# A change to a kernel

A Trainium2 kernel in raw Bass. Each change is traced through the code before it is run; then its result is given, and at the end why.

## The inputs

From the reference program:

~~~python
D_MODEL = 1024
BATCH = 1
SEQ = 2048
DEPTH = 1
DEC_BATCH = 1
DEC_SEQ = 64
PAST_LEN = 1024
CHUNK = 64
D_CONV = 1024
CONV_W = 31
N_HEADS = 16
N_KV_HEADS = 4
HEAD_DIM = 64
GROUP = N_HEADS // N_KV_HEADS
D_ATTN = N_HEADS * HEAD_DIM
IDX_HEADS = 8
IDX_DIM = 64
TOPK_MAX = 256
N_BUCKETS = 32
MAX_DIST = 128
Q_BLOCK = 128
EPS = 1e-6
SPLITS = (2 * D_CONV, D_CONV, D_ATTN, N_KV_HEADS * HEAD_DIM, N_KV_HEADS * HEAD_DIM, D_ATTN,
          IDX_HEADS * IDX_DIM, IDX_DIM, IDX_HEADS, 2 * D_MODEL)
D_IN = 2 * D_CONV + D_CONV + 2 * D_ATTN + 2 * N_KV_HEADS * HEAD_DIM + IDX_HEADS * IDX_DIM + IDX_DIM + IDX_HEADS + 2 * D_MODEL
kernel_name = 'hybrid_conformer_dsa_stream_step'
_drawn_inputs = setup_inputs
def setup_inputs(seed: int = 0) -> dict:
    key = jax.random.key(seed)
    ks = jax.random.split(key, 22)
    def n(k, shape, s):
        return jax.random.normal(k, shape, jnp.float32) * s
    return {
        'x_prompt': n(ks[0], (BATCH, SEQ, D_MODEL), 1.0),
        'x_sample': n(ks[1], (DEC_BATCH, DEC_SEQ, D_MODEL), 1.0),
        'c_prompt': n(ks[2], (BATCH, D_MODEL), 1.0),
        'c_sample': n(ks[3], (DEC_BATCH, D_MODEL), 1.0),
        'cache_k': n(ks[4], (DEPTH, DEC_BATCH, PAST_LEN, N_KV_HEADS, HEAD_DIM), 1.0),
        'cache_v': n(ks[5], (DEPTH, DEC_BATCH, PAST_LEN, N_KV_HEADS, HEAD_DIM), 1.0),
        'cache_kidx': n(ks[6], (DEPTH, DEC_BATCH, PAST_LEN, IDX_DIM), 1.0),
        'state_conv': n(ks[7], (DEPTH, DEC_BATCH, CONV_W - 1, D_CONV), 0.5),
        'rel_bias': n(ks[8], (N_BUCKETS, N_HEADS), 0.5),
        'ada_w': n(ks[9], (DEPTH, D_MODEL, 3 * D_MODEL), D_MODEL ** -0.5),
        'ada_b': n(ks[10], (DEPTH, 3 * D_MODEL), 0.02),
        'norm_pre': 1.0 + n(ks[11], (DEPTH, D_MODEL), 0.05),
        'norm_post': 1.0 + n(ks[12], (DEPTH, D_MODEL), 0.05),
        'w_in': n(ks[13], (DEPTH, D_MODEL, D_IN), D_MODEL ** -0.5),
        'conv_w': n(ks[14], (DEPTH, CONV_W, D_CONV), CONV_W ** -0.5),
        'conv_b': n(ks[15], (DEPTH, D_CONV), 0.02),
        'conv_ln_g': 1.0 + n(ks[16], (DEPTH, D_CONV), 0.05),
        'conv_ln_b': n(ks[17], (DEPTH, D_CONV), 0.02),
        'w_conv_out': n(ks[18], (DEPTH, D_CONV, D_MODEL), D_CONV ** -0.5),
        'w_attn_out': n(ks[19], (DEPTH, D_ATTN, D_MODEL), D_ATTN ** -0.5),
        'w_out': n(ks[20], (DEPTH, D_MODEL, D_MODEL), D_MODEL ** -0.5),
    }
def setup_inputs(seed=0):
    import zlib
    import numpy as np
    out = dict(_drawn_inputs(seed))
    spreads = {}
    factors = {'conv_b': 3.937, 'conv_ln_b': 5.993}
    for name, (base, spread) in spreads.items():
        noise = np.random.default_rng([zlib.crc32(name.encode()), seed]).standard_normal(out[name].shape)
        drawn = base * np.exp(spread * noise) if base else spread * noise
        out[name] = __import__('jax').numpy.asarray(drawn.astype(out[name].dtype))
    for name, factor in factors.items():
        out[name] = (out[name] * factor).astype(out[name].dtype)
    return out
~~~

## The kernel

This version passes the check below. Parts that the changes do not touch are left out, as marked.

~~~python
import math
from contextlib import ExitStack
import numpy as np
import concourse.bass as bass
from concourse import mybir
F32 = mybir.dt.float32
F32R = mybir.dt.float32r
BF16 = mybir.dt.bfloat16
F16 = mybir.dt.float16
I32 = mybir.dt.int32
ALU = mybir.AluOpType
ACT = mybir.ActivationFunctionType
AX = mybir.AxisListType
ds = bass.ds
P = 128
D = 1024
KC = D // P
SEQ, DEC, PAST = 2048, 64, 1024
T = SEQ + DEC
NT = SEQ // P
CHUNK = 64
CONV_W = 31
STATE = CONV_W - 1
HEADS, KV, HD = 16, 4, 64
GROUP = HEADS // KV
# ... lines 26 to 28 left out
EPS = 1e-6
KEYS = SEQ + PAST + DEC
SKEYS = PAST + DEC
# ... lines 32 to 39 left out
ROWW = 2 * KV * HD + HD + IH
UPAD = STATE + SEQ + STATE + DEC
YW = UPAD - STATE
NEAR = 2 * P
BROW = NEAR + P - 1
NEG = -1e30
LOWEST = -3.0e38
MASKPAD = 64
KPAD = KEYS + MASKPAD
W = T // 2
R_CONV, R_GPRE, R_GPOST, R_LNG, R_LNB, R_CONVB, R_ADAB, R_C, R_STATE = 0, 31, 32, 33, 34, 35, 36, 39, 41
# ... lines 51 to 61 left out
    half = NB // 2
# ... lines 63 to 72 left out
class Memory:
    def __init__(self, nc, ctx):
        self.nc, self.ctx = nc, ctx
        sb = lambda n, s, d=F32: ctx.enter_context(nc.sbuf_tensor(n, s, d))
        self.ident = sb("ident", [P, P])
        self.mean_ones = sb("mean_ones", [P, P])
# ... lines 79 to 86 left out
        self.psum = [ctx.enter_context(nc.psum_tensor(f"psum{i}", [P, 2048], F32)) for i in range(2)]
# ... lines 88 to 91 left out
        ctx.enter_context(nc.sbuf_tensor("arena", [P, size // 4 - 16], F32))
        self.end = self.base + size - 64
    def bank(self, n):
        return self.psum[n // 4][:, (n % 4) * 512:(n % 4 + 1) * 512]
# ... lines 96 to 100 left out
        def sem(name):
            held.append(self.nc.alloc_semaphore(name=prefix + name))
            return held[-1]
# ... lines 104 to 107 left out
    def layout(self, name, parts, at=None):
        at, out = self.base if at is None else at, []
        self.at = {}
        for k, (shape, dt) in enumerate(parts):
            size = int(np.prod(shape[1:])) * mybir.dt.size(dt)
            self.at[f"{name}{k}"] = at
            out.append(self.nc.alloc_sbuf_tensor_at(f"{name}{k}", shape, dt, offset=at))
            at += (size + 63) // 64 * 64
        assert at <= self.end, (name, at - self.end)
        return out
def setup_stage(nc, mem, x, w, scr):
    with ExitStack() as ctx:
        sem = mem.signals(ctx, "setup_")
        NA, AB = 6, 3
        parts = mem.layout("su", [
            ([P, NT + 1, D], F32), ([P, KC, ROWW], F32R), ([P, KC, ROWW], F32R), ([NROWS, D], F32)]
            + [([P, KC, 512], F32)] * AB + [([P, KC, KV * HD], F32), ([P, KC, HD], F32),
            ([P, 2, PAST], F32), ([HD, PAST], F32), ([NB, 2 * BROW], F32), ([NB, HEADS], F32), ([HEADS, 2, BROW], F32),
            ([P, KC, 2], F32), ([P, NT + 1], F32), ([P, NT + 1], F32), ([P, KC, ROWW // 4], F32), ([2, NA * 512], F32)])
# ... lines 127 to 132 left out
        s_ident, s_vt, s_vecs, s_silu = sem("ident"), sem("vt"), sem("vecs"), sem("silu")
# ... lines 134 to 138 left out
        block = ctx.enter_context(nc.Block())
# ... lines 140 to 268 left out
            def columns(j):
                pe.wait_ge(s_mrow, j + 1)
                for f in range(4 * j, 4 * j + 4):
                    last = nc.tensor.transpose(mem.bank(2)[:, 2 * f:2 * f + 2], mrow[:, f * P:(f + 1) * P], mem.ident[0:2, 0:2])
                last.then_inc(s_mt, 1)
# ... lines 274 to 303 left out
def row_stage(nc, mem, x, out, scr, xall, whi, wlo):
    with ExitStack() as ctx:
        sem = lambda n: ctx.enter_context(nc.semaphore("row_" + n))
        parts = mem.layout("rw", [([P, NT + 1, D], F32), ([P, KC, ROWW], F32R), ([P, KC, ROWW], F32R)]
                           + [([P, D], F32)] * 2 + [([P, KC, P], F32)] * 2 + [([P, KC, P], F32R)] * 4
                           + [([P, ROWW], F32)] * 2 + [([P, 3, P], F32)] * 2)
# ... lines 310 to 312 left out
        s_out = [sem("out0"), sem("out1")]
# ... lines 314 to 318 left out
        NTL = NT + 1
# ... lines 320 to 322 left out
        block = ctx.enter_context(nc.Block())
# ... lines 324 to 343 left out
        def _(pool):
            for t in range(NTL):
                pool.wait_ge(s_hi, t + 1)
                nc.gpsimd.tensor_tensor(hlo[t % 2][:], h[t % 2][:], hhi[t % 2][:].bitcast(F32), ALU.subtract).then_inc(s_lo, 1)
# ... lines 348 to 437 left out
            def columns(t):
                b = t % 2
                n = P if t < NT else DEC
                to = slice(t * P, t * P + n) if t < NT else slice(SEQ + PAST, KEYS)
                sp.wait_ge(s_kte, 2 * (t + 1))
                sp.dma_start(scr["k"].rearrange("(c p) t -> p c t", p=P)[:, :, to], kt[b][:, 0:2, 0:n]).then_inc(s_out[b], 16)
                sp.dma_start(scr["ki"][:, to], kt[b][0:HD, 2, 0:n]).then_inc(s_out[b], 16)
# ... lines 445 to 459 left out
        for _, steps in sections:
            self.first.append(self.first[-1] + steps)
    def run(self, engine, body, ahead=None, behind=None):
# ... lines 463 to 473 left out
        self.nc, self.raw, self.whi, self.wlo, self.psum = nc, raw, whi, wlo, psum
# ... lines 475 to 506 left out
def score_stage(nc, mem, w, scr):
    offs = score_offset(NT)
    with ExitStack() as ctx:
        sem = lambda n: ctx.enter_context(nc.semaphore("qi_" + n))
        parts = mem.layout("qi", [([P, offs + SKEYS], F32)])
# ... lines 512 to 518 left out
        psum = [thirds(mem.psum[b][:, 0:1536], 512) for b in range(2)]
# ... lines 520 to 523 left out
        block = ctx.enter_context(nc.Block())
        @block.sync
        def _(sp):
            for half in range(2):
                for k, part in enumerate(("hhi", "hlo")):
                    sp.dma_start(act_of[half][k][:].bitcast(F32), scr[part][:, :, half * W:(half + 1) * W]).then_inc(s_act[half], 16)
        @block.gpsimd
        def _(pool):
            for n in range(8):
                pr.load(pool, n % 2, n // 2, w_in[:, :, C_QI + (n % 4) * P:C_QI + (n % 4 + 1) * P])
                pr.cast(pool, n % 2, n // 2)
        @block.tensor
        def _(pe):
            for n in range(8):
                half = n // 4
                if n % 4 == 0:
                    pe.wait_ge(s_act[half], 32)
                pr.product(pe, n % 2, n // 2, *act_of[half])
        @block.scalar
        def _(act):
            nc.scalar.preload_act_table(ACT.Copy)
            for n in range(8):
                b, half = n % 2, n // 4
                act.wait_ge(pr.s_mm, n + 1)
                if n >= 2:
                    act.wait_ge(s_store[b], 16 * (n // 2))
                nc.scalar.copy(thirds(stage[b], W // 3), psum[b][:, :, 0:W // 3]).then_inc(pr.s_read, 1)
                act.wait_ge(pr.s_read, n + 1)
                act.dma_start(scr["qi"][(n % 4) * P:(n % 4 + 1) * P, half * W:(half + 1) * W], stage[b][:]).then_inc(s_store[b], 16)
            for b in range(2):
                act.wait_ge(s_store[b], 16 * 4)
    with ExitStack() as ctx:
        sem = lambda n: ctx.enter_context(nc.semaphore("sc_" + n))
# ... lines 557 to 564 left out
        block = ctx.enter_context(nc.Block())
        @block.sync
        def _(sp):
            for half in range(2):
                sp.dma_start(ki_raw[half * HD:(half + 1) * HD, :], scr["ki"]).then_inc(s_ki, 16)
            for n, t in enumerate(tiles):
                b = n % 2
                q = P if t < NT else DEC
                if n >= 2:
                    sp.wait_ge(s_lo, n - 1)
                if t == NT:
                    sp.wait_ge(s_pad, 1)
                for half in range(2):
                    sp.dma_start(qraw[b][half * HD:(half + 1) * HD, :, 0:q],
                                 scr["qi"].rearrange("(h d) t -> d h t", d=HD)[:, :, t * P:t * P + q]).then_inc(s_q[b], 16)
        @block.gpsimd
        def _(pool):
            for n, t in enumerate(tiles):
                b = n % 2
                if t == NT:
                    pool.wait_ge(s_lo, n - 1)
                    nc.gpsimd.memset(qraw[b][:, :, DEC:P], 0.0).then_inc(s_pad, 1)
                    pool.wait_ge(s_pad, 1)
                pool.wait_ge(s_q[b], 32 * (n // 2 + 1))
                if n >= 2:
                    pool.wait_ge(s_mm, IH * (n - 1))
                nc.gpsimd.tensor_copy(qhi[b][:], qraw[b][:]).then_inc(s_hi, 1)
                pool.wait_ge(s_hi, n + 1)
                nc.gpsimd.tensor_tensor(qlo[b][:], qraw[b][:], qhi[b][:].bitcast(F32), ALU.subtract).then_inc(s_lo, 1)
# ... lines 594 to 616 left out
        def _(pe):
            pe.wait_ge(s_kis, 2)
            count = 0
            for n, t in enumerate(tiles):
                key0, width = keys_of(t)
                pe.wait_ge(s_lo, n + 1)
                for h in range(IH):
                    if count >= 2:
                        pe.wait_ge(s_relu, count - 1)
                    dst = mem.psum[count % 2]
                    for at, m in widths(0, width):
                        nc.tensor.matmul(dst[:, at:at + m], qhi[n % 2][:, h, :], ki[:, key0 + at:key0 + at + m], start=True, stop=False)
                        last = nc.tensor.matmul(dst[:, at:at + m], qlo[n % 2][:, h, :], ki[:, key0 + at:key0 + at + m], start=False, stop=True)
                    last.then_inc(s_mm, 1)
                    count += 1
        @block.scalar
        def _(act):
            nc.scalar.preload_act_table(ACT.Relu)
            count = 0
            for t in tiles:
                _, width = keys_of(t)
                for h in range(IH):
                    act.wait_ge(s_mm, count + 1)
                    if count >= 2:
                        act.wait_ge(s_acc, count - 1)
                    nc.scalar.activation(relu[count % 2][:, 0:width], mem.psum[count % 2][:, 0:width], ACT.Relu).then_inc(s_relu, 1)
                    count += 1
    return scores, kept
class Chain:
    def __init__(self, engine, sem, done=0):
        self.engine, self.sem, self.done = engine, sem, done
    def after(self, instruction):
        instruction.then_inc(self.sem, 1)
        self.done += 1
        self.engine.wait_ge(self.sem, self.done)
class Search:
    SCALAR = (15, 12, 14, 11, NT)
# ... lines 654 to 661 left out
def count_signs(nc, act, search, scores, r, junks, cells, s_cand, s_sign):
    act.wait_ge(s_cand, r + 1)
    done = len(search.SCALAR) * r
    for k, t in enumerate(search.SCALAR):
        j = search.column[t]
        if done + k >= 2:
            act.wait_ge(s_sign, done + k - 1)
        nc.scalar.activation(junks[(done + k) % 2][:, 0:keys_of(t)[1]], part_of(scores, t), ACT.Sign,
                             bias=cells["candidate"][:, j:j + 1].bitcast(F32), scale=-1.0, accum_out=cells["count"][:, j:j + 1]).then_inc(s_sign, 1)
def select_keys(nc, dve, search, s_chain, s_cand, s_sign, scores, masks, cells, junk, equal, rank):
# ... lines 672 to 682 left out
    def reach(tiles, threshold, compare=ALU.is_lt):
        done = chain.done
        for k, t in enumerate(tiles):
            j = search.column[t]
            if k >= 2:
                dve.wait_ge(s_chain, done + k - 1)
            nc.vector.tensor_scalar(junks[k % 2][:, 0:keys_of(t)[1]], part_of(scores, t), threshold[:, j:j + 1].bitcast(F32), None,
                                    compare, ALU.add, accum_out=count[:, j:j + 1]).then_inc(s_chain, 1)
        chain.done += len(tiles)
        dve.wait_ge(s_chain, chain.done)
    def decide(r):
        dve.wait_ge(s_sign, len(search.SCALAR) * (r + 1))
        chain.after(nc.vector.tensor_tensor(short[:], count[:], goal[:], ALU.is_gt))
        if r == 0:
            chain.after(nc.vector.tensor_scalar(flip[:], short[:], -1.0, None, ALU.mult))
            nc.vector.tensor_tensor(candidate[:], flip[:], bit[:].to_broadcast([P, NT - 1]), ALU.bitwise_xor).then_inc(s_cand, 1)
# ... lines 699 to 728 left out
        width = keys_of(t)[1]
# ... lines 730 to 734 left out
        width = keys_of(t)[1]
# ... lines 736 to 746 left out
def gate_stage(nc, mem, w, scr, scores, kept):
    total = score_offset(NT) + SKEYS
    search = Search()
    with ExitStack() as ctx:
        sem = mem.signals(ctx, "gate_")
        ntk = NT - 1
        parts = mem.layout("gt", [([P, total], F32)] + [([P, KC, P], F32)] * 2
# ... lines 754 to 763 left out
        UW, YH = STATE + SEQ + STATE + DEC - W, SEQ + STATE + DEC - W
        (masks, *conv) = mem.layout("cv", [([P, total + MASKPAD], BF16)] + [([P, UW], F32)] * 4 + [([P, YH], F32)] * 4)
        u, y = conv[0:4], conv[4:8]
        psum = [thirds(mem.psum[b][:, 0:1536], 512) for b in range(2)]
        pr = Products(nc, sem, raw, whi, wlo, psum, mem.ones)
# ... lines 769 to 784 left out
        u_done = [sum(1 for p in pairs[:m] if p[1] == "u") for m in range(len(pairs) + 1)]
        o_done = [m - u_done[m] for m in range(len(pairs) + 1)]
        TAPS = 2 * (CONV_W + 1)
        block = ctx.enter_context(nc.Block())
        def weights(kind, i, b):
            first, steps = kinds[kind][0:2]
            if kind == "u":
                first, at = first + (1 - b) * D, i * P
# ... lines 793 to 796 left out
        def _(sp):
            def conv_load(k):
                half, c = k // 4, 2 * (k % 4)
                for c, e in ((c, 2 * (k % 2)), (c + 1, 2 * (k % 2) + 1)):
                    rows = scr["u"][c * P:(c + 1) * P, :]
                    if half == 0:
                        sp.dma_start(u[e][:, STATE:STATE + W], rows[:, 0:W]).then_inc(s_uload[k % 2], 16)
                    else:
                        sp.dma_start(u[e][:, 0:STATE + SEQ - W], rows[:, W - STATE:SEQ]).then_inc(s_uload[k % 2], 16)
                        sp.dma_start(u[e][:, UW - DEC:UW], rows[:, SEQ:T]).then_inc(s_uload[k % 2], 16)
            def conv_store(k):
                half, c = k // 4, 2 * (k % 4)
                sp.wait_ge(s_tap, TAPS * (k + 1))
                for c, e in ((c, 2 * (k % 2)), (c + 1, 2 * (k % 2) + 1)):
                    to = scr["y"][c * P:(c + 1) * P, :]
                    to, of = (to[:, 0:W], y[e][:, 0:W]) if half == 0 else (to[:, W:YW], y[e][:])
                    sp.dma_start(to, of).then_inc(s_ystore[k % 2], 16)
            sp.wait_ge(pr.s_mm, 6)
            sp.wait_ge(mem.s_bias, 16)
            for k, name in enumerate(("bias", "biasT")):
                to = scr[name][:, 0:P * BROW].rearrange("h (q r) -> h q r", q=P)
                sp.dma_start(to, scr["rows"][:, k * BROW:(k + 1) * BROW].unsqueeze(1).to_broadcast([HEADS, P, BROW])).then_inc(mem.s_bias, 16)
# ... lines 819 to 832 left out
        def _(pool):
# ... lines 834 to 837 left out
            def gated(m):
# ... lines 839 to 842 left out
                nc.gpsimd.tensor_tensor(ustage[:], stage[e][:], stage[e + 1][:], ALU.mult).then_inc(s_u, 1)
# ... lines 844 to 854 left out
        def _(pe):
            def block_of(m, b, split, first=False, last=False):
# ... lines 857 to 862 left out
                for c in range(KC):
                    if first:
                        pe.wait_ge(s_act[c], 32)
                    for k, (wt, a) in enumerate(((whi, ahi), (whi, alo), (wlo, ahi))):
                        for j in range(3):
                            ins = nc.tensor.matmul(psum[b][:, j, 0:W // 3], wt[b][:, c, :], a[:, c, j * (W // 3):(j + 1) * (W // 3)],
                                                   start=(c == 0 and k == 0), stop=(c == KC - 1 and k == 2))
                    if last and c < KC - 1:
                        ins.then_inc(s_chunk, 1)
                ins.then_inc(pr.s_mm, 1)
# ... lines 873 to 885 left out
        def _(act):
            def evict(m, b):
                half, kind, i = pairs[m]
                _, _, func, scale, dest = kinds[kind]
                act.wait_ge(pr.s_mm, 2 * m + b + 1)
                if kind == "u":
# ... lines 892 to 896 left out
                    nc.scalar.activation(thirds(at, W // 3), psum[b][:, :, 0:W // 3], ACT.Copy if b else func).then_inc(pr.s_read, 1)
# ... lines 898 to 902 left out
                nc.scalar.activation(thirds(stage[b], W // 3), psum[b][:, :, 0:W // 3], func, scale=scale).then_inc(pr.s_read, 1)
                act.wait_ge(pr.s_read, 2 * m + b + 1)
                to = scr[dest][(2 * i + b) * P:(2 * i + b + 1) * P, half * W:(half + 1) * W]
                act.dma_start(to, stage[b][:]).then_inc(s_store[b], 16)
# ... lines 907 to 910 left out
            def keep(n):
                if n < BLOCKS:
                    act.wait_ge(pr.s_split, n + 1)
                    for k, part in enumerate((whi, wlo)):
                        act.dma_start(scr["ws"][n, k], part[n % 2][:].rearrange("p c f -> p (c f)").bitcast(F32)).then_inc(s_wst[n % 2], 16)
            def fetch(n):
                if BLOCKS <= n < 2 * BLOCKS:
# ... lines 918 to 921 left out
                    for k, part in enumerate((whi, wlo)):
# ... lines 923 to 934 left out
            for m, (half, kind, i) in enumerate(pairs):
                if i == 0 and kind in ("u", "gc"):
                    nc.scalar.preload_act_table(kinds[kind][2])
# ... lines 938 to 955 left out
        def _(dve):
            select_keys(nc, dve, search, s_chain, s_cand, s_sign, scores, masks, cells, junk, equal, rank)
            for b in range(4):
                last = nc.vector.memset(u[b][:, 0:STATE], 0.0)
            last.then_inc(s_clear, 1)
            def gated(m):
                e = 2 * (m % 2)
                dve.wait_ge(pr.s_read, 2 * (m + 1))
                dve.wait_ge(s_ustore, 16 * u_done[m])
                nc.vector.tensor_tensor(ustage[:], stage[e][:], stage[e + 1][:], ALU.mult).then_inc(s_u, 1)
            dve.wait_ge(pr.s_split, BLOCKS)
            gated_at = {52 + 17 * j: half_pairs + j for j in range(KC)}
            step = 0
            for k in range(8):
                half = k // 4
                width = W if half == 0 else YH
                both = [(2 * (k % 4) + e, u[2 * (k % 2) + e], y[2 * (k % 2) + e]) for e in range(2)]
                base = TAPS * k
                dve.wait_ge(s_uload[k % 2], 32 * (k // 2 + 1) if half == 0 else 64 + 64 * (k // 2 - 1))
                for c, mine, _ in both:
                    if half:
                        ins = nc.vector.tensor_copy(mine[:, UW - DEC - STATE:UW - DEC], mem.vecs[:, c, R_STATE:R_STATE + STATE])
                    else:
                        ins = nc.vector.memset(mine[:, 0:STATE], 0.0)
                    ins.then_inc(s_tap, 1)
                dve.wait_ge(s_tap, base + 2)
                if k >= 2:
                    dve.wait_ge(s_ystore[k % 2], 32 * (k // 2))
                for k_ in range(CONV_W):
                    for e, (c, mine, to) in enumerate(both):
                        tap = mem.vecs[:, c, R_CONV + k_:R_CONV + k_ + 1]
                        if k_ == 0:
                            ins = nc.vector.tensor_scalar(to[:, 0:width], mine[:, 0:width], tap, mem.vecs[:, c, R_CONVB:R_CONVB + 1],
                                                          ALU.mult, ALU.add)
                        else:
                            dve.wait_ge(s_tap, base + 2 * k_ + e + 1)
                            ins = nc.vector.scalar_tensor_tensor(to[:, 0:width], mine[:, k_:k_ + width], tap, to[:, 0:width], ALU.mult, ALU.add)
                        ins.then_inc(s_tap, 1)
                        if step in gated_at:
                            gated(gated_at[step])
                        step += 1
                dve.wait_ge(s_tap, base + TAPS)
    return masks
def norm_stage(nc, mem, out, scr):
# ... lines 1000 to 1087 stand in the diff
                width = chunks[n][2]
                act.wait_ge(s_diff, n + 1)
# ... lines 1090 to 1104 stand in the diff
                for c in range(KC):
# ... lines 1106 to 1141 stand in the diff
                width = chunks[n][2]
                mine = y[n % YB][:, :, 0:width]
# ... lines 1144 to 1159 stand in the diff
class AttentionPlan:
    LAG = 2
    MOST = 4
    TILES = [t for k in range(NT // 2) for t in (k, NT - 1 - k)] + [NT]
    def __init__(self):
        self.units = [(g, t) for g in range(KV) for t in self.TILES]
        self.blocks = [-(-keys_of(t)[1] // P) for _, t in self.units]
        self.first, self.pairs = [], []
        for u, n in enumerate(self.blocks):
            self.first.append(len(self.pairs))
            self.pairs += [(u, list(range(b, min(b + 2, n)))) for b in range(0, n, 2)]
        self.last = self.first[1:] + [len(self.pairs)]
        self.last = [n - 1 for n in self.last]
        items = [(u, h, c) for u in range(len(self.units)) for h in range(GROUP) for c in range(len(self.chunks(u)))]
        latest, step, room = [], None, 0
        for u, h, c in reversed(items):
            due = self.first[u] - 3
            if step is None or due < step:
                step, room = due, self.MOST
            elif room == 0:
                step, room = step - 1, self.MOST
            room -= 1
            latest.append(step)
        latest.reverse()
        self.begin = latest[0] - 2
        placed, step, count = [], self.begin, 0
        for item, by in zip(items, latest):
            u = item[0]
            opens = max(self.last[u - 3] + 1, min(self.last[u - 3] + 3, self.first[u] - 7)) if u >= 3 else self.begin
            while step < opens or (step < by and count >= (3 if step % 3 == 0 else 2)):
                step, count = step + 1, 0
            assert step <= self.first[u] - 3
            placed.append((step,) + item)
            count += 1
        self.end = len(self.pairs) + self.LAG + 4
        self.steps = range(self.begin, self.end)
        self.chunks_at = {s: [x[1:] for x in placed if x[0] == s] for s in self.steps}
        done = [max(x[0] for x in placed if x[1] == u) for u in range(len(self.units))]
        at = lambda when: {s: [u for u, w in enumerate(when) if w == s] for s in self.steps}
        self.negate_at = at(done)
        self.shift_at = at([s + 1 for s in done])
# ... lines 1201 to 1214 left out
    def queries(self, u):
        return P if self.units[u][1] < NT else DEC
    def near(self, u):
        width = keys_of(self.units[u][1])[1]
        if self.units[u][1] == NT:
            return 448, P + DEC, 0
        n = min(NEAR, width)
        return min(512, width), n, NEAR - n
    def chunks(self, u):
        width = keys_of(self.units[u][1])[1]
        last = self.near(u)[0]
# ... lines 1226 to 1233 left out
def attention_stage(nc, mem, x, out, scr, masks):
    total = score_offset(NT) + SKEYS
    plan = AttentionPlan()
    units, pairs = plan.units, plan.pairs
    NTL = NT + 1
    VB = (SEQ + PAST) // P + 1
    GW = GROUP * HD
    VW = HD + 1
    Q4 = GROUP * P
    with ExitStack() as ctx:
        sem = lambda n: ctx.enter_context(nc.semaphore("att_" + n))
        parts = mem.layout("at", [([P, total + MASKPAD], BF16)]
# ... lines 1246 to 1260 left out
        masks_, kst, k2, vst, vraw = parts[0], parts[1:3], parts[3:5], parts[5:7], parts[7]
        bias, bth, btl = parts[8:10], parts[10:12], parts[12:14]
        qraw, qhi, q2 = parts[14:16], parts[16:19], parts[19:22]
        prob, phi = parts[22:25], parts[25:28]
        near, junk = parts[28:30], parts[30:32]
        accs, orow = parts[32:34], parts[34:36]
        ga, astage = parts[36:39], parts[39:41]
        zs, ident4, ident_r = parts[41:43], parts[43], parts[44]
        mx, neg, rinv = parts[45:48]
        plo = [nc.alloc_sbuf_tensor_at(f"at_plo{i}", [P, 2, 512], F32R, offset=mem.at[f"at{22 + i}"]) for i in range(3)]
        ktmp = nc.alloc_sbuf_tensor_at("at_ktmp", [P, KPAD // 2], F32R, offset=mem.at["at7"])
        st = [mem.psum[0][:, k * 1024:(k + 1) * 1024].rearrange("p (b n) -> p b n", b=2) for k in range(2)]
        acc, zbank, ring = mem.bank(4), mem.bank(5), [mem.bank(6), mem.bank(7)]
        s_v, s_k, s_b = sem("v"), sem("k"), sem("b")
        s_q, s_ga, s_st = [sem("q0"), sem("q1")], [sem(f"ga{i}") for i in range(3)], [sem("st0"), sem("st1")]
        s_set, s_vst, s_ktmp, s_kst, s_bias, s_query, s_near = (sem(n) for n in ("set", "vst", "ktmp", "kst", "bias", "query", "near"))
# ... lines 1277 to 1279 left out
        low = slice(HD, P)
        s_k2, s_pad = sem("k2"), sem("pad")
        ktmp0 = nc.alloc_sbuf_tensor_at("at_ktmp0", [P, KPAD], F32R, offset=mem.at["at22"])
        block = ctx.enter_context(nc.Block())
        def bank(key):
            return ring[plan.slot[key] % 2]
# ... lines 1286 to 1289 left out
        def _(sp):
            def group(g):
                cols = slice(g * HD, (g + 1) * HD)
# ... lines 1293 to 1295 left out
                if g >= 2:
                    end = NTL * (g - 1) - 1
                    sp.wait_ge(s_S, plan.last[end] + 1)
                    sp.wait_ge(s_near, GROUP * (end + 1))
# ... lines 1300 to 1305 left out
                sp.dma_start(vraw[0:DEC, VB - 1, :], out["v_sample"][:, cols]).then_inc(s_v, 16)
                heads = slice(g * GROUP, (g + 1) * GROUP)
                if g == 0:
                    sp.wait_ge(mem.s_bias, 48)
                sp.dma_start(bias[g % 2][:], scr["bias"][heads, P - 1:P - 1 + P * (BROW - 1)]
# ... lines 1311 to 1331 left out
            def store(u):
# ... lines 1333 to 1335 left out
                sp.dma_start(scr["a"][g * GW:(g + 1) * GW, t * P:t * P + n].rearrange("(c p) t -> p c t", p=P),
                             astage[u % 2][:, :, 0:n]).then_inc(s_st[u % 2], 16)
# ... lines 1338 to 1347 left out
            for b in range(2):
                sp.wait_ge(s_st[b], 16 * (len(units) // 2))
        @block.gpsimd
        def _(pool):
# ... lines 1352 to 1354 left out
            def group_values(g):
                b = g % 2
                pool.wait_ge(s_near, GROUP * (NTL * (g - 1) + 9 if g else 1))
                nc.gpsimd.memset(vraw[DEC:P, VB - 1, :], 0.0).then_inc(s_vst, 1)
# ... lines 1359 to 1397 left out
            def nears(u):
# ... lines 1399 to 1402 left out
                for h in range(GROUP):
                    e = GROUP * u + h
                    if e >= 2:
                        before = (u, h - 2) if h >= 2 else (u - 1, h + 2)
                        pool.wait_ge(s_ring, plan.slot[("max",) + before + (len(plan.chunks(before[0])) - 1,)] + 1)
                    if width > n:
                        nc.gpsimd.tensor_copy(near[e % 2][:, 0:width - n], masks[:, o:o + width - n])
                    nc.gpsimd.tensor_tensor(near[e % 2][:, width - n:width], bias[g % 2][:, h, c0:c0 + n],
                                            masks[:, o + width - n:o + width], ALU.add).then_inc(s_near, 1)
# ... lines 1412 to 1423 left out
        def _(pe):
            def scores(j, k):
                u, mine = pairs[j]
# ... lines 1427 to 1452 left out
            def values(j, k):
                u, mine = pairs[j]
# ... lines 1455 to 1465 left out
                end = b == plan.blocks[u] - 1
# ... lines 1467 to 1503 left out
            def columns(u):
                n = plan.queries(u)
                ring_free(("cols", u))
                pe.wait_ge(s_ring, plan.slot[("rows", u)] + 1)
                for c in range(2):
                    last = nc.tensor.transpose(bank(("cols", u))[:, c * n:(c + 1) * n], orow[u % 2][0:n, c * P:(c + 1) * P], mem.ident[0:n, 0:n])
                last.then_inc(s_rp, 1)
# ... lines 1511 to 1531 left out
        def _(act):
# ... lines 1533 to 1539 left out
            for s in plan.steps:
                j = plan.pair(s)
                if j is not None:
                    u, mine = pairs[j]
                    n = GROUP * plan.queries(u)
                    src = st[j % 2][:, 0:len(mine), 0:n]
# ... lines 1546 to 1563 left out
        def _(dve):
# ... lines 1565 to 1609 left out
            def rows(u):
                n = plan.queries(u)
                src = bank(("rows", u))[0:n, 0:GROUP * (VW + 1)].rearrange("p (h d) -> p h d", h=GROUP)
# ... lines 1613 to 1622 left out
            def columns(u):
                n = plan.queries(u)
                dve.wait_ge(s_rp, plan.slot[("cols", u)] + 1)
                dve.wait_ge(s_ga[u % 3], 16 * (u // 3 + 1))
                if u >= 2:
                    dve.wait_ge(s_st[u % 2], 16 * (u // 2))
                nc.vector.tensor_tensor(astage[u % 2][:, :, 0:n], bank(("cols", u))[:, 0:2 * n].rearrange("p (c q) -> p c q", c=2),
                                        ga[u % 3][:, :, 0:n], ALU.mult).then_inc(s_gate, 1)
                dve.wait_ge(s_gate, u + 1)
                nc.vector.memset(rinv[:, u % 2, :], 1.0).then_inc(s_ring, 1)
            for s in plan.steps:
# ... lines 1634 to 1638 left out
                if j is not None:
                    u, mine = pairs[j]
# ... lines 1641 to 1648 left out
def branch_stage(nc, mem, w, scr):
    STEPS = KC // 2
    runs = [(half, branch) for half in range(2) for branch in range(2)]
    source, weight = ("c", "a"), ("w_conv_out", "w_attn_out")
    with ExitStack() as ctx:
        sem = lambda n: ctx.enter_context(nc.semaphore("br_" + n))
        parts = mem.layout("br", [([P, KC, W], F32R)] * 4 + [([P, KC, P], F32)] * 2 + [([P, KC, P], F32R)] * 4
# ... lines 1656 to 1659 left out
        psum = [thirds(mem.psum[b][:, 0:1536], 512) for b in range(2)]
# ... lines 1661 to 1665 left out
        block = ctx.enter_context(nc.Block())
        @block.sync
        def _(sp):
            def moving(r):
                t0, n = runs[r][0] * W, W
                if r >= 2:
                    sp.wait_ge(pr.s_mm, KC * (r - 1))
                sp.dma_start(acts[r % 2][1][:, :, 0:n].bitcast(F32),
                             scr[source[runs[r][1]]].rearrange("(c p) t -> p c t", p=P)[:, :, t0:t0 + n]).then_inc(s_load[r % 2], 16)
            def step(r, i, before):
                src = w[weight[runs[r][1]]][0].rearrange("(c p) (i g f) -> p c i g f", p=P, g=2, f=P)
                for b in range(2):
                    pr.load(sp, b, before, src[:, :, ds(i, 1), b, :].rearrange("p c i f -> p (c i) f"))
                if not is_later(i) and r + 1 < len(runs):
                    moving(r + 1)
            moving(0)
            sections.run(sp, step)
# ... lines 1683 to 1710 left out
            def step(r, i, before):
                for b in range(2):
                    pr.split(pool, b, before)
                    if is_later(i):
                        store(r, i - 1, b, before - 1)
                    elif r:
                        store(r - 1, STEPS - 1, b, before - 1)
# ... lines 1718 to 1723 left out
        def _(pe):
            def step(r, i, before):
                if not is_later(i):
                    pe.wait_ge(s_acts, 2 * KC * (r + 1))
                for b in range(2):
                    pr.product(pe, b, before, *acts[r % 2])
            sections.run(pe, step)
# ... lines 1731 to 1759 left out
def output_stage(nc, mem, x, w, out, scr):
    with ExitStack() as ctx:
        sem = lambda n: ctx.enter_context(nc.semaphore("out_" + n))
        parts = mem.layout("ou", [([P, KC, D], F32R)] * 2 + [([P, 2, D], F32)] + [([P, KC, P], F32R)] * 4 + [([P, D], F32)] * 4
                           + [([P, 2], F32)] * 4 + [([P, KC, D], F32)])
        whi, wlo, gain = parts[0:3]
        mhi, mlo, xt, yt = parts[3:5], parts[5:7], parts[7:9], parts[9:11]
        ssq, ms, inv, newton, raw = parts[11:16]
        psum = [mem.psum[b][:, 0:D] for b in range(2)]
# ... lines 1769 to 1771 left out
        s_hi, s_lo, s_mm, s_ss, s_dve, s_sqrt, s_y = (sem(n) for n in ("hi", "lo", "mm", "ss", "dve", "sqrt", "y"))
        HW = D // 2
        PER = 7
        block = ctx.enter_context(nc.Block())
# ... lines 1776 to 1794 left out
        def _(sp):
            for j in range(2):
                sp.dma_start(raw[:, :, j * HW:(j + 1) * HW],
                             w["w_out"][0].rearrange("(c p) n -> p c n", p=P)[:, :, j * HW:(j + 1) * HW]).then_inc(s_w, 16)
            def load(t, b, before):
                n = DEC if sample(t) else P
                if is_later(before):
                    sp.wait_ge(s_mm, t - 1)
                sp.dma_start(mlo[b][:, :, 0:n].bitcast(F32),
                             scr["m2"].rearrange("(c p) t -> p c t", p=P)[:, :, ds(t * P, n)]).then_inc(s_m[b], 16)
                if is_later(before):
                    sp.wait_ge(s_y, t - 1)
                src = x["x_sample"][0] if sample(t) else x["x_prompt"][0, ds(t * P, P), :]
                sp.dma_start(xt[b][0:n, :], src).then_inc(s_x[b], 16)
            tiles(sp, load)
        @block.scalar
        def _(act):
            nc.scalar.preload_act_table(ACT.Sqrt)
            def high(t, b, before):
                act.wait_ge(s_m[b], 16 * (before + 1))
                nc.scalar.copy(mhi[b][:], mlo[b][:].bitcast(F32)).then_inc(s_hi, 1)
            def square(t, b, before):
                if is_later(before):
                    act.wait_ge(s_sqrt, t)
                act.wait_ge(s_mm, t + 1)
                nc.scalar.activation(squares[b], psum[b], ACT.Square, accum_out=ssq[:, b:b + 1]).then_inc(s_ss, 1)
                act.wait_ge(s_dve, PER * t + 1)
                nc.scalar.activation(inv[:, b:b + 1], ms[:, b:b + 1], ACT.Sqrt).then_inc(s_sqrt, 1)
            ahead(act, high, square)
# ... lines 1824 to 1884 left out
        def _(pool):
            def store(t, b, before):
                pool.wait_ge(s_y, t + 1)
                dst, n = (out["y_sample"], DEC) if sample(t) else (out["y_prompt"][ds(t * P, P), :], P)
                pool.dma_start(dst, yt[b][0:n, :]).then_inc(s_store[b], 16)
            tiles(pool, store)
            pool.wait_ge(s_store[0], 16 * (NT // 2 + 1))
            pool.wait_ge(s_store[1], 16 * (NT // 2))
def build(nc, x, w, out, scr, upto=99, probe=None):
    with ExitStack() as ctx:
        mem = Memory(nc, ctx)
# ... lines 1896 to 1934 left out
    for name, shape, _ in OUTPUTS:
# ... lines 1936 to 1941 left out
~~~

## The check

Each version is built for the chip and then run in the instruction-level simulator with its race detector on. The run must end, and the outputs must be finite and agree with the reference within bounds. A version can fail by a data race, a semaphore race, a deadlock, NaN or inf, wrong values, a read of memory that it has not written, or a refusal by the build. The simulator fills memory that was never written with NaN and refuses most reads of bytes that still belong to an earlier tile. The race detector takes semaphore waits and drains, with what follows from them, as order. Queue order serves between TensorE's matmuls and transposes, except in the row-tile case below; on another engine it does not order a compute instruction's write after an earlier compute instruction's read, whatever the distance. It also counts as data races, when nothing orders them, two engines on one PSUM bank and 32-partition quadrant, reads included; two matmuls from different row tiles of one tiling mode into one bank and quadrant; and two Pool instructions in which different Q7 cores both read or both write the same 16 partitions, the cores being counted from each operand's start partition. A wait on an engine's compute instruction covers its earlier compute instructions. Most reads of SBUF or PSUM bytes last written under another tensor's name are refused, padding included.

## Change 1, to the kernel above

~~~diff
--- before.py
+++ after.py
@@ -1000,88 +1000,122 @@
     total = score_offset(NT) + SKEYS
     with ExitStack() as ctx:
         sem = mem.signals(ctx, "norm_")
-        CW, YB, GB = 512, 4, 2
-        parts = mem.layout("nm", [([P, total + MASKPAD], BF16)] + [([P, KC, CW], F32)] * (YB + GB + 1) + [([P, CW], F32)] * 4
-                           + [([P, KC, 2, STATE], F32), ([STATE, 2, D], F32), ([P, 1], F32)])
+        CW, YB, GB = 512, 5, 3
+        J = CW // P
+        parts = mem.layout("nm", [([P, total + MASKPAD], BF16)] + [([P, KC, CW], F32)] * (YB + GB + 1)
+                           + [([P, KC, 2, STATE], F32), ([STATE, 2, D], F32)] + [([P, J], F32)] * 6 + [([P, J], I32)] * 2)
         y, gc, sq = parts[1:1 + YB], parts[1 + YB:1 + YB + GB], parts[1 + YB + GB]
-        inv, tmp = parts[2 + YB + GB:4 + YB + GB], parts[4 + YB + GB:6 + YB + GB]
-        tails, states, eps = parts[6 + YB + GB:]
-        chunks = [(c, c, CW) for c in range(0, SEQ, CW)] + [(SEQ + STATE, SEQ, DEC)]
+        tails, states = parts[2 + YB + GB:4 + YB + GB]
+        col, v, t_, r = parts[4 + YB + GB:6 + YB + GB], parts[6 + YB + GB], parts[7 + YB + GB], parts[8 + YB + GB:10 + YB + GB]
+        half, guess = parts[10 + YB + GB:12 + YB + GB]
+        widths_ = (CW // 2, CW, CW, CW, CW // 2)
+        chunks = [(SEQ + STATE, SEQ, DEC)] + [(sum(widths_[:k]), sum(widths_[:k]), n) for k, n in enumerate(widths_)]
         N = len(chunks)
         s_y, s_store = [sem(f"y{i}") for i in range(YB)], [sem(f"store{i}") for i in range(YB)]
         s_gc = [sem(f"gc{i}") for i in range(GB)]
-        s_eps, s_mean, s_diff, s_sq, s_var, s_root, s_step, s_unit, s_silu, s_out = (
-            sem(n) for n in ("eps", "mean", "diff", "sq", "var", "root", "step", "unit", "silu", "out"))
+        s_sum, s_col, s_mean, s_diff, s_sq, s_var, s_step, s_root, s_inv, s_unit, s_silu, s_out = (
+            sem(n) for n in ("sum", "col", "mean", "diff", "sq", "var", "step", "root", "inv", "unit", "silu", "out"))
         s_tail, s_tt, s_st = sem("tail"), sem("tt"), sem("st")
-        mean, var = [mem.bank(0), mem.bank(1)], [mem.bank(2), mem.bank(3)]
+        STEPS = 11
+        MAGIC = float(0x5f3759df)
+        mean, inv = [mem.bank(0), mem.bank(1)], [mem.bank(2), mem.bank(3)]
+        sums, var = [mem.bank(6)[:, J * b:J * (b + 1)] for b in range(2)], [mem.bank(7)[:, J * b:J * (b + 1)] for b in range(2)]
+        turned = mem.psum[1][0:STATE, 0:D]
         block = ctx.enter_context(nc.Block())
+        def columns(n):
+            width = chunks[n][2]
+            return [(j, min(P, width - j * P)) for j in range(-(-width // P))]
+        def live(n):
+            return min(P, chunks[n][2]), len(columns(n))
         @block.sync
         def _(sp):
             def load_y(n):
-                col, tok, width = chunks[n]
+                at, tok, width = chunks[n]
                 if n >= YB:
                     sp.wait_ge(s_store[n % YB], 16 * (n // YB))
-                sp.dma_start(y[n % YB][:, :, 0:width], scr["y"].rearrange("(c p) t -> p c t", p=P)[:, :, col:col + width]).then_inc(s_y[n % YB], 16)
+                sp.dma_start(y[n % YB][:, :, 0:width], scr["y"].rearrange("(c p) t -> p c t", p=P)[:, :, at:at + width]).then_inc(s_y[n % YB], 16)
             def load_gc(n):
-                col, tok, width = chunks[n]
+                at, tok, width = chunks[n]
                 if n >= GB:
                     sp.wait_ge(s_out, n - GB + 1)
                 sp.dma_start(gc[n % GB][:, :, 0:width], scr["gc"].rearrange("(c p) t -> p c t", p=P)[:, :, tok:tok + width]).then_inc(s_gc[n % GB], 16)
-            load_y(0)
-            load_y(1)
+            for n in range(3):
+                load_y(n)
             load_gc(0)
-            tail_of = scr["u"].rearrange("(c p) t -> p c t", p=P)
-            for k, end in enumerate((SEQ, T)):
-                sp.dma_start(tails[:, :, k, :], tail_of[:, :, end - STATE:end]).then_inc(s_tail, 16)
-            load_y(2)
+            load_y(3)
             load_gc(1)
-            load_y(3)
+            load_y(4)
+            load_gc(2)
+            for n in range(GB, N):
+                load_gc(n)
+                if n + YB - GB < N:
+                    load_y(n + YB - GB)
             sp.wait_ge(s_st, 2)
             sp.dma_start(out["conv_prompt"], states[:, 0, :]).then_inc(s_tail, 16)
             sp.dma_start(out["conv_sample"], states[:, 1, :]).then_inc(s_tail, 16)
-            for n in range(2, N):
-                load_gc(n)
-                if n + 2 >= YB and n + 2 < N:
-                    load_y(n + 2)
             sp.wait_ge(s_tail, 64)
         @block.gpsimd
         def _(pool):
-            nc.gpsimd.memset(eps[:], EPS).then_inc(s_eps, 1)
-            for n, (col, tok, width) in enumerate(chunks):
+            tail_of = scr["u"].rearrange("(c p) t -> p c t", p=P)
+            for k, end in enumerate((SEQ, T)):
+                pool.dma_start(tails[:, :, k, :], tail_of[:, :, end - STATE:end]).then_inc(s_tail, 16)
+            for n, (at, tok, width) in enumerate(chunks):
                 pool.wait_ge(s_out, n + 1)
                 pool.dma_start(scr["c"].rearrange("(c p) t -> p c t", p=P)[:, :, tok:tok + width], y[n % YB][:, :, 0:width]).then_inc(s_store[n % YB], 16)
             for i in range(YB):
                 pool.wait_ge(s_store[i], 16 * len(range(i, N, YB)))
         @block.tensor
         def _(pe):
-            def sums(n):
-                width = chunks[n][2]
+            def over_channels(of, src, n):
+                for j, m in columns(n):
+                    for c in range(KC):
+                        last = nc.tensor.matmul(of[0:m, j:j + 1], src[:, c, j * P:j * P + m], mem.mean_ones[:, 0:1], start=(c == 0), stop=(c == KC - 1))
+                return last
+            def spread(of, src, n):
+                for j, m in columns(n):
+                    last = nc.tensor.matmul(of[:, j * P:j * P + m], src[0:m, j:j + 1].to_broadcast([m, P]), mem.ident[0:m, 0:m], start=True, stop=True)
+                return last
+            def sum_of(n):
                 pe.wait_ge(s_y[n % YB], 16 * (n // YB + 1))
                 if n >= 2:
+                    pe.wait_ge(s_col, n - 1)
+                over_channels(sums[n % 2], y[n % YB], n).then_inc(s_sum, 1)
+            def spread_mean(n):
+                pe.wait_ge(s_col, n + 1)
+                if n >= 2:
                     pe.wait_ge(s_diff, n - 1)
-                for c in range(KC):
-                    last = nc.tensor.matmul(mean[n % 2][:, 0:width], mem.mean_ones[:], y[n % YB][:, c, 0:width], start=(c == 0), stop=(c == KC - 1))
-                last.then_inc(s_mean, 1)
+                spread(mean[n % 2], col[n % 2], n).then_inc(s_mean, 1)
             def squares(n):
-                width = chunks[n][2]
                 pe.wait_ge(s_sq, n + 1)
                 if n >= 2:
+                    pe.wait_ge(s_root, n - 1)
+                over_channels(var[n % 2], sq, n).then_inc(s_var, 1)
+            def spread_root(n):
+                pe.wait_ge(s_root, n + 1)
+                if n >= 2:
                     pe.wait_ge(s_unit, n - 1)
-                for c in range(KC):
-                    last = nc.tensor.matmul(var[n % 2][:, 0:width], mem.mean_ones[:], sq[:, c, 0:width], start=(c == 0), stop=(c == KC - 1))
-                last.then_inc(s_var, 1)
-            sums(0)
-            sums(1)
+                spread(inv[n % 2], r[n % 2], n).then_inc(s_inv, 1)
+            sum_of(0)
+            sum_of(1)
+            spread_mean(0)
+            spread_mean(1)
+            sum_of(2)
             for n in range(N):
                 squares(n)
                 if n + 2 < N:
-                    sums(n + 2)
-                if n == 0:
+                    spread_mean(n + 2)
+                spread_root(n)
+                if n + 3 < N:
+                    sum_of(n + 3)
+                if n == N - 3:
                     pe.wait_ge(s_tail, 32)
-                    for k in range(2):
-                        for c in range(KC):
-                            last = nc.tensor.transpose(mem.psum[1][0:STATE, k * D + c * P:k * D + (c + 1) * P], tails[:, c, k, :], mem.ident[:])
-                        last.then_inc(s_tt, 1)
+                if n in (N - 3, N - 2):
+                    k = n - (N - 3)
+                    if k:
+                        pe.wait_ge(s_st, 1)
+                    for c in range(KC):
+                        last = nc.tensor.transpose(turned[:, c * P:(c + 1) * P], tails[:, c, k, :], mem.ident[:])
+                    last.then_inc(s_tt, 1)
         @block.scalar
         def _(act):
             def square(n):
@@ -1090,15 +1124,6 @@
                 if n:
                     act.wait_ge(s_var, n)
                 nc.scalar.activation(sq[:, :, 0:width], y[n % YB][:, :, 0:width], ACT.Square).then_inc(s_sq, 1)
-            def root(n):
-                width = chunks[n][2]
-                act.wait_ge(s_var, n + 1)
-                if n >= 2:
-                    act.wait_ge(s_unit, n - 1)
-                r = inv[n % 2][:, 0:width]
-                nc.scalar.activation(r, var[n % 2][:, 0:width], ACT.Ln, bias=eps[:]).then_inc(s_root, 1)
-                act.wait_ge(s_root, 2 * n + 1)
-                nc.scalar.activation(r, r, ACT.Exp, scale=-0.5).then_inc(s_root, 1)
             def swish(n):
                 width = chunks[n][2]
                 act.wait_ge(s_unit, n + 1)
@@ -1106,36 +1131,63 @@
                     last = nc.scalar.activation(y[n % YB][:, c, 0:width], y[n % YB][:, c, 0:width], ACT.Silu, bias=mem.vecs[:, c, R_LNB:R_LNB + 1],
                                                 scale=mem.vecs[:, c, R_LNG:R_LNG + 1])
                 last.then_inc(s_silu, 1)
-            act.wait_ge(s_eps, 1)
+            nc.scalar.preload_act_table(ACT.Silu)
             square(0)
             for n in range(N):
                 if n + 1 < N:
                     square(n + 1)
-                root(n)
                 if n:
                     swish(n - 1)
+                if n >= N - 2:
+                    k = n - (N - 2)
+                    act.wait_ge(s_tt, k + 1)
+                    nc.scalar.copy(states[:, k, :], turned).then_inc(s_st, 1)
             swish(N - 1)
         @block.vector
         def _(dve):
             def wide(t, width):
                 return t[:, 0:width].unsqueeze(1).to_broadcast([P, KC, width])
+            def means(n):
+                m, k = live(n)
+                dve.wait_ge(s_sum, n + 1)
+                if n >= 2:
+                    dve.wait_ge(s_mean, n - 1)
+                nc.vector.tensor_copy(col[n % 2][0:m, 0:k], sums[n % 2][0:m, 0:k]).then_inc(s_col, 1)
             def centre(n):
                 width = chunks[n][2]
                 mine = y[n % YB][:, :, 0:width]
                 dve.wait_ge(s_mean, n + 1)
                 nc.vector.tensor_tensor(mine, mine, wide(mean[n % 2], width), ALU.subtract).then_inc(s_diff, 1)
+            def root(n):
+                m, k = live(n)
+                own = (slice(0, m), slice(0, k))
+                x_, t, g, h, to = v[own], t_[own], guess[own], half[own], r[n % 2][own]
+                done = STEPS * n
+                def step(ins):
+                    nonlocal done
+                    ins.then_inc(s_step, 1)
+                    done += 1
+                    dve.wait_ge(s_step, done)
+                dve.wait_ge(s_var, n + 1)
+                if n >= 2:
+                    dve.wait_ge(s_inv, n - 1)
+                step(nc.vector.tensor_scalar(x_, var[n % 2][own], EPS, None, ALU.add))
+                step(nc.vector.tensor_scalar(h, v[:].bitcast(I32)[own], 1, None, ALU.logical_shift_right))
+                step(nc.vector.tensor_scalar(g, h, -1.0, MAGIC, ALU.mult, ALU.add))
+                now = guess[:].bitcast(F32)[own]
+                for turn in range(3):
+                    step(nc.vector.tensor_tensor(t, now, now, ALU.mult))
+                    step(nc.vector.scalar_tensor_tensor(t, t, -0.5, x_, ALU.mult, ALU.mult))
+                    ins = nc.vector.scalar_tensor_tensor(to, t, 1.5, now, ALU.add, ALU.mult)
+                    if turn < 2:
+                        step(ins)
+                    else:
+                        ins.then_inc(s_root, 1)
+                    now = to
             def scale(n):
                 width = chunks[n][2]
-                mine, r, t = y[n % YB][:, :, 0:width], inv[n % 2][:, 0:width], tmp[n % 2][:, 0:width]
-                dve.wait_ge(s_root, 2 * n + 2)
-                nc.vector.tensor_tensor(t, r, r, ALU.mult).then_inc(s_step, 1)
-                dve.wait_ge(s_step, 4 * n + 1)
-                nc.vector.scalar_tensor_tensor(t, var[n % 2][:, 0:width], EPS, t, ALU.add, ALU.mult).then_inc(s_step, 1)
-                dve.wait_ge(s_step, 4 * n + 2)
-                nc.vector.tensor_scalar(t, t, -0.5, 1.5, ALU.mult, ALU.add).then_inc(s_step, 1)
-                dve.wait_ge(s_step, 4 * n + 3)
-                nc.vector.tensor_tensor(r, r, t, ALU.mult).then_inc(s_step, 1)
-                dve.wait_ge(s_step, 4 * n + 4)
+                mine = y[n % YB][:, :, 0:width]
+                dve.wait_ge(s_inv, n + 1)
                 dve.wait_ge(s_sq, n + 1)
                 nc.vector.tensor_tensor(mine, mine, wide(inv[n % 2], width), ALU.mult).then_inc(s_unit, 1)
             def gated(n):
@@ -1144,16 +1196,17 @@
                 dve.wait_ge(s_silu, n + 1)
                 dve.wait_ge(s_gc[n % GB], 16 * (n // GB + 1))
                 nc.vector.tensor_tensor(mine, mine, gc[n % GB][:, :, 0:width], ALU.mult).then_inc(s_out, 1)
+            means(0)
+            means(1)
             centre(0)
             centre(1)
             for n in range(N):
-                scale(n)
-                if n == 0:
-                    for k in range(2):
-                        dve.wait_ge(s_tt, k + 1)
-                        nc.vector.tensor_copy(states[:, k, :], mem.psum[1][0:STATE, k * D:(k + 1) * D]).then_inc(s_st, 1)
+                if n + 2 < N:
+                    means(n + 2)
+                root(n)
                 if n + 2 < N:
                     centre(n + 2)
+                scale(n)
                 if n:
                     gated(n - 1)
             gated(N - 1)
~~~

### Trace

1. Hunks in order.
- Layout: `YB, GB = 5, 3`, nine `[P, KC, 512]` buffers instead of seven. `inv`, `tmp` and `eps` leave SBUF. `col`, `v`, `t_`, `r`, `half` and `guess`, each `[P, 4]`, arrive.
- Chunks: six, with the 64-column sample first, then widths 256, 512, 512, 512, 256.
- PSUM: `mean` on banks 0 and 1, `inv` on banks 2 and 3, both `sums` halves in bank 6, both `var` halves in bank 7, `turned` on banks 4 and 5.
- Sync: new load order. Pool: loads `tails`. PE: `sum_of`, `spread_mean`, `squares`, `spread_root`, and transposes at n = 3 and 4.
- Scalar: `root` goes, and `states` copies come at n = 4 and 5. Vector: `means`, a Newton `root`, and a new order of work.

2. Space. The nine buffers take 147456 bytes. Masks take about 37 KB if the score row is near 18.5 thousand columns. `tails` is 1920, `states` 8192, and the eight small parts 512 after padding. The sum is about 195 KB. The `su` layout already places 69632 + 37376 + 4096 + 49152 + 8192 + 2048 + 8192 + 4096 + about 6.3 KB + 4672 + 12288, about 206 KB, in the same arena. The new layout fits.

3. Chunks. Starts are 0, 256, 768, 1280, 1792 and the last ends at 2048. The sample is read from column 2078 of `y` and token 2048 of `gc`. Coverage is complete, and N = 6.

4. New matmuls. `over_channels` has stationary `[128, m]` and moving `mean_ones[:, 0:1]`, giving `[m, 1]`. Each column's group closes at c = 7 before the next `start`. The Trainium skill's PSUM page says `first_mm` clears bits and not data, so finished columns and the other half keep their values. `spread` has stationary `[m, 128]` by zero step and moving `ident[0:m, 0:m]`, giving `[128, m]` with entry q equal to `src[q]`. The arithmetic is right, and only rows `0:m` are read, which `means` or `root` wrote.

5. Does a chunk of `y` get overwritten too soon? `load_y(5)` takes slot 0 and waits for `s_store[0]` at 16, the store of chunk 0. `load_gc(3)` waits for `s_out` at 1, chunk 0's gating. `centre(n)` writes in place after `s_mean` at n + 1, which PE issues after `sum_of(n)`. `scale(n)` waits for `s_sq`. Each reuse has a line.

6. Vector `root(n)`. It has three opening steps, then 3 + 3 + 2 counted steps, 11 in all, matching `STEPS = 11`. The last instruction increments `s_root`. It still reads `t_`, which `root(n + 1)` rewrites, but `scale(n)` stands between and waits for `s_inv` at n + 1, and PE issues that only after `s_root` at n + 1. The int shift and fp32 subtraction from the magic number round by tens of units out of about 1.6e9, harmless to a seed, and three Newton turns follow. `r[n % 2]` is rewritten only after `s_inv` at n - 1. Values look sound.

7. Tails. Pool raises `s_tail` to 32 with two loads, and PE waits for 32 at n = 3. `turned` is copied by scalar at its n = 4, and PE's second group waits for `s_st` at 1 at its n = 4. For a cycle, scalar's n = 4 needs `s_diff` 6 (PE `spread_mean(5)` at n = 3), `s_var` 5 (PE `squares(4)`, before the wait) and `s_unit` 4. All precede PE's wait, so no cycle. Sync's stores follow `s_st` 2 and bring `s_tail` to 64.

8. Banks 0 to 3: `spread_mean(2)` waits for `s_diff` at 1 before rewriting bank 0, and `spread_root(2)` waits for `s_unit` at 1 before rewriting bank 2. Even and odd chunks sit in different banks, so one may be read as the other is written.

9. Bank 7 holds both halves of `var`. Can `squares(n + 1)` write there as `root(n)` reads? PE passes `pe.wait_ge(s_root, n + 1)` in `spread_root(n)` before reaching `squares(n + 1)`. The read of `var` in `root(n)` is complete by then. For n = 0, `squares(1)` follows `spread_root(0)`, which needs `s_root` 1. Ordered on every trip.

10. Bank 6 holds both halves of `sums`. In the loop, `sum_of(n + 3)` follows `spread_root(n)`, which waited for `s_root` at n + 1. Vector runs `means(n + 2)` before `root(n)`, so that wait covers it. For n = 0, `sum_of(3)` follows `means(2)`; for n = 2, `sum_of(5)` follows `means(4)`. `sum_of(2)` comes after `spread_mean(1)`, which waits for `s_col` at 2, so `means(0)` and `means(1)` are finished.

11. The prologue remains: `sum_of(0)` then `sum_of(1)`. For n = 1 the guard `if n >= 2` is false, so PE waits only for `s_y[1]` at 16 and writes bank 6, columns 4 and 5, partitions 0 to 127. `sum_of(0)` has already raised `s_sum` to 1. That releases `means(0)`, which waits for `s_sum` at 1, skips its own `n >= 2` wait, and reads `sums[0][0:64, 0:1]`, bank 6, quadrants 0 and 1.

12. Does anything order that read with `sum_of(1)`? The first PE wait on `s_col` stands in `spread_mean(0)`, after `sum_of(1)`. `means(0)` waits for 1 and not 2. `s_y[1]` comes from a sync DMA with no wait on vector. Nothing orders them. Their columns differ, but the Trainium skill's PSUM page says a different address in the same bank and quadrant still collides, and the check counts such a pair by bank and quadrant.

13. Weighing. Space, loads, values, tails and bank 7 close. The unordered pair on bank 6 depends on no schedule where order is taken from semaphores, and it comes at the start of the stage, before any output. The later arrival of the 1 MiB load of chunk 1 may separate the two in time, but it gives no order. The expected failure is a PSUM bank race between the matmuls of `sum_of(1)` and the vector copy of `means(0)`.

Verdict before the run: it fails with a data race (chance of passing: 10 in 100).

### Result

The version failed with a data race.

~~~text
PsumBankConflict: PSUM bank conflict (core 0): PE WRITE(psum1) and the earlier DVE READ(psum1) both use PSUM bank 6, partitions 0-31, and nothing orders them: the earlier instruction is DVE instruction #1474 and engine PE is only synchronized with DVE instructions through #1473.
Prior Instruction I-9850 : DVE TensorCopy wait:S[norm_sum]>=1 out=[dt.float32@nm12_9351_set:[[4, 64], [1, 1]]] in=[dt.float32@psum1_set+1024:[[2048, 64], [1, 1]]]  update:S[norm_col]++1
Current Instruction I-9415 :  PE Matmult wait:S[norm_y1]>=16 out=[dt.float32@psum1_set+1028:[[2048, 128], [1, 1]]] in=[dt.float32@mean_ones_set:[[128, 128], [1, 1]], dt.float32@nm2_9341_set:[[4096, 128], [1, 128]]] start_tensor_calc=True stop_tensor_calc=False tile_size=(128, 128) tile_position=(0, 0) 
~~~

## Trying a fix

Steps 11 and 12 found this fault. I-9850, DVE instruction #1474, is `means(0)`; I-9415 is a matmul of `sum_of(1)`, at offset 1028 against 1024 in bank 6. The `s_col` wait in `spread_mean(0)` supplies the missing order once it precedes `sum_of(1)`.

~~~diff
--- before.py
+++ after.py
@@ -1097,6 +1097,6 @@
                 spread(inv[n % 2], r[n % 2], n).then_inc(s_inv, 1)
             sum_of(0)
+            spread_mean(0)
             sum_of(1)
-            spread_mean(0)
             spread_mean(1)
             sum_of(2)
~~~

`spread_mean(0)` waits for `s_col` at 1, so `means(0)` has finished before `sum_of(1)` writes bank 6. That wait needs only `sum_of(0)`, so no cycle arises, and `spread_mean(1)` still guards `sum_of(2)`. No count or space changes. The remaining risk is a fault that this one hid: the zero-step stationary operand, the integer seed, or the transposes late in the loop. Their waits close on paper. Chance of passing: 84 in 100.

The patched version stopped with an error in the simulator.

~~~text
RuntimeError: Attempt to update semaphore #160 norm_tail but it's being used by a software dma
~~~

### A second try, on top of the first

The first try is not contradicted: the bank conflict on bank 6 no longer shows, and a second fault that it hid now does. The message names semaphore #160, `norm_tail`, as updated while a software DMA uses it. Change 1 moved the two loads of `tails` to `pool.dma_start`, and DMAs issued from Pool are the software kind; they bring `s_tail` to 32. The two stores of `states` stayed on sync, a hardware queue, and still increment `s_tail`, to 64. Before the change all four were sync's. The count was sound, as step 7 says, but the semaphore now has two kinds of owner. A repair has to give each kind its own. A new semaphore for sync's stores, awaited at 32, keeps the loads on Pool as the change wants. The other printed semaphores of this stage have one kind each.

~~~diff
--- before.py
+++ after.py
@@ -1016,5 +1016,5 @@
         s_sum, s_col, s_mean, s_diff, s_sq, s_var, s_step, s_root, s_inv, s_unit, s_silu, s_out = (
             sem(n) for n in ("sum", "col", "mean", "diff", "sq", "var", "step", "root", "inv", "unit", "silu", "out"))
-        s_tail, s_tt, s_st = sem("tail"), sem("tt"), sem("st")
+        s_tail, s_tt, s_st, s_states = sem("tail"), sem("tt"), sem("st"), sem("states")
         STEPS = 11
         MAGIC = float(0x5f3759df)
@@ -1052,7 +1052,7 @@
                     load_y(n + YB - GB)
             sp.wait_ge(s_st, 2)
-            sp.dma_start(out["conv_prompt"], states[:, 0, :]).then_inc(s_tail, 16)
-            sp.dma_start(out["conv_sample"], states[:, 1, :]).then_inc(s_tail, 16)
-            sp.wait_ge(s_tail, 64)
+            sp.dma_start(out["conv_prompt"], states[:, 0, :]).then_inc(s_states, 16)
+            sp.dma_start(out["conv_sample"], states[:, 1, :]).then_inc(s_states, 16)
+            sp.wait_ge(s_states, 32)
         @block.gpsimd
         def _(pool):
~~~

Only Pool's loads touch `s_tail` now, and PE's wait for 32 stays. The two stores bring `s_states` to 32, which sync awaits before the block ends. One more semaphore is the new cost, and the allocation is likely to have room, though some of its lines are left out. What stays open is a fault in a later stage or in the values, since the run has not yet reached the end. Chance of passing: 86 in 100.

The patched version passed the check.

The run shows that the race detector finds no unordered pair and that the outputs agree with the reference within the bounds; the patched version was not run on a chip. The bank fault is cured by real order, with nothing added beyond it: `sum_of(1)` gives up only its overlap with `means(0)`. The run of the first try, with that swap alone, no longer showed the bank conflict, though it stopped before its end. The second try separates the two kinds of DMA, and Pool keeps its loads. A semaphore for each kind was not the only repair: all four DMAs on one kind, as before the change, would also have left `s_tail` with one kind of owner.

## Why change 1 failed

The deciding rule is the one that step 12 used, and the check states it: two engines on one bank and 32-partition quadrant need an order, whatever the address. Before the change, even and odd chunks had `mean` in banks 0 and 1, so a guard that starts at `n >= 2` was enough. The page that step 12 names reports an error and wrong read data for real overlaps, so a run on a chip could go wrong when the copy meets the matmuls in time. No run shows such an overlap here.

The second rule is the simulator's: its message refuses an update of a semaphore that a software DMA uses. The message does not name the update, but sync's two stores are the only ones of `s_tail` beside Pool's loads. The stores start only after `s_st` at 2, so after PE's wait for 32, and no wait could pass early. The second try therefore meets the simulator's rule, and no run shows that a chip would meet this fault. The Trainium skill's DMA page makes Pool's DMAs software and sync's hardware. Before the change sync alone raised `s_tail`.

The trace in hindsight. The forecast of a bank race was right, and steps 11 and 12 decided it. Step 7 was not enough: it let sync's stores "bring `s_tail` to 64" and checked the count and the cycle, but not that Pool's loads are software DMAs and sync's stores are not. Step 13, "Space, loads, values, tails and bank 7 close", carried that gap on, and the race hid it until the first try. The first try's forecast named the transposes but not the semaphore.

Recounted: bank 6 starts at psum1 column 1024, and half 1 at column 1028. `root(n)` has 3 + 3 + 3 + 2 = 11 counted steps, the same sum as in step 6.

Step 2 rested on a score row guessed from left-out lines. The failing version was built and ran as far as the race, so the assertion in `layout` held and the space doubt closes. The patched version leaves the chunks, the Newton root, the `spread` matmuls and both bank 7 halves as the change wrote them, and its pass agrees with steps 3 to 6, 8 and 9.

To carry over. When the two halves of a double-buffered PSUM tile are packed into one bank, check the prologue trips that the `n >= 2` guard exempts: where they share a 32-partition quadrant, the second producer and the first consumer need an order, either way round, since disjoint columns do not separate engines. When a DMA moves to Pool, check also which other DMAs raise its semaphore.
